# A change to a kernel

A Trainium2 kernel in Tile. Each change is traced through the code before it is run; then its result is given, and at the end why.

## The inputs

From the reference program:

~~~python
D_MODEL = 1024
BATCH = 1
SEQ = 256
DEPTH = 4
GRID_W = 64
CTX_LEN = 256
N_MIXERS = 3
EPS = 1e-6
NEG_INF = -1e30
ROPE_BASE = 10000.0
ADA_STD = 0.02
A_HEADS = 16
A_KV_HEADS = 4
A_HEAD_DIM = 64
A_WINDOW = 128
A_BLOCK = 128
A_WIDTH = A_HEADS * A_HEAD_DIM
A_KV_WIDTH = A_KV_HEADS * A_HEAD_DIM
A_IN = 2 * A_WIDTH + 2 * A_KV_WIDTH
B_HEADS = 8
B_NOPE = 128
B_ROPE = 64
B_VDIM = 128
B_Q_RANK = 256
B_KV_RANK = 128
B_BLOCK = 128
B_WIDTH = B_HEADS * B_VDIM
B_IN = B_Q_RANK + B_KV_RANK + B_ROPE + B_WIDTH
C_HEADS = 4
C_QK_DIM = 128
C_V_DIM = 256
C_QK_WIDTH = C_HEADS * C_QK_DIM
C_WIDTH = C_HEADS * C_V_DIM
C_CONV = 5
C_CHUNK = 128
C_IN = 2 * C_QK_WIDTH + 3 * C_WIDTH + 4 * C_HEADS
F_BIAS = 3.0
DEPTH_2 = 1
ATTN_HEADS = 8
ATTN_HD = 64
ATTN_WIDTH = ATTN_HEADS * ATTN_HD
DILATED_PATTERNS = ((128, 1), (512, 4), (2048, 16))
ATTN_BLOCK = 128
DN_HEADS = 4
DN_KD = 128
DN_VD = 128
DN_QK_WIDTH = DN_HEADS * DN_KD
DN_V_WIDTH = DN_HEADS * DN_VD
CONV_K = 4
DN_CHUNK = 64
def setup_inputs(seed=0):
    out = dict(first_inputs(seed))
    for name, value in second_inputs(seed + 1).items():
        if name != "x":
            out[name + "_2"] = value
    return out
def setup_inputs(seed=0):
    import zlib
    import numpy as np
    out = dict(_drawn_inputs(seed))
    spreads = {}
    factors = {'l0_sink': 8.0,
     'l1_g_qa': 3.266,
     'l3_sink': 8.0,
     'norm1_w_2': 4.444,
     'dt_bias_2': 4.01,
     'dn_norm_w_2': 7.798,
     'b_router_2': 64.0,
     'b1_2': 64.0,
     'b2_2': 64.0,
     'norm2_w_2': 8.0}
    for name, (base, spread) in spreads.items():
        noise = np.random.default_rng([zlib.crc32(name.encode()), seed]).standard_normal(out[name].shape)
        drawn = base * np.exp(spread * noise) if base else spread * noise
        out[name] = jnp.asarray(drawn.astype(out[name].dtype))
    for name, factor in factors.items():
        out[name] = (out[name] * factor).astype(out[name].dtype)
    return out
~~~

## The kernel

This version passes the check below. Parts that the changes do not touch are left out, as marked.

~~~python
from contextlib import ExitStack
import numpy as np
import concourse.bass as bass
import concourse.tile as tile
from concourse import mybir
from concourse._compat import with_exitstack
F32 = mybir.dt.float32
F32R = mybir.dt.float32r
BF16 = mybir.dt.bfloat16
I32 = mybir.dt.int32
AF = mybir.ActivationFunctionType
ALU = mybir.AluOpType
AX = mybir.AxisListType
PSUM = bass.MemoryType.PSUM
# ... lines 15 to 36 left out
def tile_model(ctx: ExitStack, tc: tile.TileContext, A, out):
    nc = tc.nc
    V, S, G, T = nc.vector, nc.scalar, nc.gpsimd, nc.tensor
    const = ctx.enter_context(tc.tile_pool(name="const", bufs=1))
    dram = ctx.enter_context(tc.tile_pool(name="dram", bufs=1, space=bass.MemoryType.DRAM))
    ph1 = ctx.enter_context(ExitStack())
    def right(name, bufs):
        return ph1.enter_context(tc.tile_pool(name=name, bufs=bufs, side="right"))
# ... lines 45 to 52 left out
    ps = psst.enter_context(tc.tile_pool(name="ps", bufs=2, space=PSUM))
# ... lines 54 to 59 left out
    ident = cb[:, 0:128]
# ... lines 61 to 68 left out
    slots = const.tile([128, 64], F32, name="slots")
# ... lines 70 to 84 left out
        V.tensor_tensor(lo, src, hi, op=ALU.subtract)
# ... lines 86 to 99 left out
    def psum(tag, shape=(512,), rows=128, bufs=None):
        if len(shape) == 1:
            return ps.tile([rows, shape[0]], F32, name=tag, tag=tag, bufs=bufs)
        return ps.tile([rows, *shape], F32, name=tag, tag=tag, bufs=bufs)
    def mm(o, l, r, start=True, stop=True):
        return T.matmul(o, l, r, start=start, stop=stop)
    def evac(o, i):
        cnt[0] += 1
        if cnt[0] % 2:
            S.activation(o, i, AF.Copy)
        else:
            V.tensor_copy(o, i)
# ... lines 112 to 125 left out
        V.tensor_tensor(dst, th2, src, op=ALU.mult)
# ... lines 127 to 144 left out
    def quarters(p, ls, chs, start, stop):
        def prod(g):
            return mm(p[32 * g:32 * g + 32, :], ls[g // 2], chs[g // 2][:, g % 2, :], start, stop)
        first = prod(2)
        with tc.issue_after(first.ins), tc.high_priority():
# ... lines 150 to 177 left out
        V.tensor_tensor(m, p, brow, op=ALU.add)
# ... lines 179 to 183 left out
    def mod_cols(m, gpre, nj, pool=None):
        p = psum("ada", (4, 128), bufs=1)
        for q in range(4):
            T.transpose(p[:, q, :], m[:, q * 128:(q + 1) * 128], ident)
# ... lines 188 to 201 left out
    def gate_bcast(m, nj, pool, tag, bufs=None, ptag="t"):
        gs = []
        parts = halves(m)
        for j in range(nj):
            g = pool.tile([128, 1024], F32, name="gateb", tag=tag, bufs=bufs)
            for b in range(2):
                p = psum(ptag)
                spread(p, 128 + 2 * b + j, parts)
                evac(g[:, b * 512:(b + 1) * 512], p)
# ... lines 211 to 230 left out
        for hh in range(2):
# ... lines 232 to 238 left out
    def make_hT(a, b, t, hT):
# ... lines 240 to 242 left out
        for hh in range(2):
            p = psum("t", (4, 128))
            f = tmp.tile([128, 4, 128], F32, name="hf", tag="th")
            for q in range(4):
                k = hh * 4 + q
                T.transpose(p[:, q, :], xn[:, k * 128:(k + 1) * 128], ident)
# ... lines 249 to 265 left out
    def gate_proj(src, n, hT, nt):
# ... lines 267 to 270 left out
        for t in range(0, nt, 2):
# ... lines 272 to 276 left out
            evac(gr, pr)
            for q in range(2):
                T.transpose(p[:, t + q, :], gr[:, q * 128:(q + 1) * 128], ident[0:n, 0:n])
# ... lines 280 to 338 left out
        V.tensor_tensor(b, b, ropeS, op=ALU.mult)
# ... lines 340 to 343 left out
    def first_layer(lp, w_v, w_k):
# ... lines 345 to 347 left out
        def tokens(t):
            nc.sync.dma_start(x[t], A["xin"][t])
            xn = normalised(t, hT)
            for hh in range(2):
                p = psum("t", (4, 128))
                for q in range(4):
                    k = hh * 4 + q
                    T.transpose(p[:, q, :], xn[:, k * 128:(k + 1) * 128], ident)
                for q in range(2):
                    evac(xT[2 * hh + q][:, :, t * 128:(t + 1) * 128], p[:, 2 * q:2 * q + 2])
        def modulation(hh):
# ... lines 359 to 368 left out
            for q in range(4):
                T.transpose(p[:, q, :], m[:, q * 128:(q + 1) * 128], ident)
# ... lines 371 to 390 left out
        for hh in range(2):
# ... lines 392 to 405 left out
    def layer_a(i, need_ctx, hT):
        NQ = 512 if need_ctx else 256
        nj = 2 if need_ctx else 1
        with ExitStack() as st:
# ... lines 410 to 422 left out
            if i == 0:
                hT, pk, pv = first_layer(lp, w_v, w_k)
                nc.sync.dma_start(cr, A["crope"])
                for m in range(2):
                    evac(kTs[m], pk[m])
                for t in range(4):
                    evac(v[:, t, :], pv[t])
            else:
                wv, wk = w_v(), w_k()
            for a in range(2 if i else 0):
                for t in range(2 * a, 2 * a + 2):
                    p = psum("mm", (256,))
                    proj_t(p, t, wv, hT)
                    evac(v[:, t, :], p)
                sl = slice(256 * a, 256 * a + 256)
                for m in range(2):
                    p = psum("mm", (256,))
                    proj_f(p, wk[m], hT, sl)
                    evac(kTs[m][:, sl], p)
# ... lines 442 to 452 left out
            if i == 0:
                nc.sync.dma_start(slots, A["slots"])
            for t in range(8):
# ... lines 456 to 458 left out
                evac(qT, p)
# ... lines 460 to 470 left out
                for hf in range(2):
# ... lines 472 to 506 left out
                    for qt in range(2):
# ... lines 508 to 510 left out
                        for kb in range(4):
                            T.transpose(tp[:, kb, :], e[:, kb * 128:(kb + 1) * 128], ident)
                        evac(pT[:, :, qt * 128:(qt + 1) * 128], tp)
                    if need_ctx:
                        e = es_[ei + 2]
                        tp = psum("t", (4, 128))
                        for qt in range(2):
                            V.tensor_scalar(e[:, qt * 256:(qt + 1) * 256], e[:, qt * 256:(qt + 1) * 256],
                                            den[:, 4 * hf + 2 + qt:4 * hf + 3 + qt], None, ALU.mult)
                            for kb in range(2):
                                T.transpose(tp[:, 2 * kb + qt, :], e[:, qt * 256 + kb * 128:qt * 256 + (kb + 1) * 128], ident)
                        evac(pTc.rearrange("p a b -> p (a b)"), tp.rearrange("p a b -> p (a b)"))
# ... lines 523 to 558 left out
    def layer_b(i, hT):
        scale = 192.0 ** -0.5
        with ExitStack() as st:
# ... lines 562 to 577 left out
            def compress(part, t, w1):
# ... lines 579 to 594 left out
                for q in range(2):
                    T.transpose(tp[:, q, :], an[:, q * 128:(q + 1) * 128], ident)
# ... lines 597 to 620 left out
            for h in range(8):
                if h % 2 == 0:
                    uq = wsplit(A["l1_w_uq"][h // 2], (2, 384))
                    qs = []
                    for j in (2, 0, 1):
# ... lines 626 to 632 left out
                        evac(q, p)
# ... lines 634 to 640 left out
                    for j in range(2):
# ... lines 642 to 648 left out
                        evac(v, p)
# ... lines 650 to 656 left out
                for qt in range(2):
# ... lines 658 to 671 left out
                    for kb in range(4):
                        T.transpose(tp[:, kb, :], e[:, kb * 128:(kb + 1) * 128], ident)
                    evac(pT[:, :, sl], tp)
# ... lines 675 to 690 left out
                for qt in range(2):
                    V.tensor_scalar(e[:, qt * 256:(qt + 1) * 256], e[:, qt * 256:(qt + 1) * 256], rd2[:, qt:qt + 1], None, ALU.mult)
                    for kb in range(2):
                        T.transpose(tp[:, 2 * kb + qt, :], e[:, qt * 256 + kb * 128:qt * 256 + (kb + 1) * 128], ident)
                evac(pTc.rearrange("p a b -> p (a b)"), tp.rearrange("p a b -> p (a b)"))
# ... lines 696 to 711 left out
    def layer_c(i, hT):
        with ExitStack() as st:
# ... lines 714 to 724 left out
            def values(h):
# ... lines 726 to 728 left out
                for t in range(4):
                    p = psum("mm", (256,))
                    proj_t(p, t, wv, hT)
                    evac(va[:, t, 0:256], p)
# ... lines 733 to 760 left out
            for d in range(2):
                for t in range(4):
                    mm(pc[32 * d:32 * d + 32, t * 128:(t + 1) * 128], lf[:, d, t, :], tri[d])
                    mm(pu[32 * d:32 * d + 32, t * 128:(t + 1) * 128], ug[:, d, t, :], ident)
# ... lines 765 to 799 left out
            for q in range(4):
                tp = psum("t", (4, 64))
                for t in range(4):
                    T.transpose(tp[:, t, :], qr[q][:, t, :], ident[0:64, 0:64])
                evac(qc[:, q], tp)
# ... lines 805 to 808 left out
            V.tensor_tensor(adx, ident[0:64, 0:64].unsqueeze(2).to_broadcast([64, 64, 4]),
# ... lines 810 to 814 left out
            evac(alb.rearrange("p a b -> p (a b)"), p)
            for h in range(4):
# ... lines 817 to 840 left out
                for t in range(4):
                    T.transpose(tp[:, t, :], kT[:, t * 128:(t + 1) * 128], ident)
                evac(kt, tp)
# ... lines 844 to 847 left out
                evac(ST, ss)
                hs = lp.tile([128, 4, 256], F32, name="hs", tag="hs", bufs=1)
                for d in range(2):
# ... lines 851 to 861 left out
                    for j, t in enumerate(CHUNK_ORDER[d]):
# ... lines 863 to 869 left out
                        if j < 3:
# ... lines 871 to 877 left out
                            else:
                                evac(Cn, p3)
# ... lines 880 to 905 left out
                for j in range(2):
                    tp = psum("t", (4, 128))
                    for t in range(4):
                        T.transpose(tp[:, t, :], hs[:, t, j * 128:(j + 1) * 128], ident)
# ... lines 910 to 925 left out
    def mixer(hT):
        ring0 = ring_pool(0)
        with ExitStack() as st:
# ... lines 929 to 984 left out
            for h in range(4):
                for j in range(3):
# ... lines 987 to 998 left out
                    for t in range(2):
                        T.transpose(tp[:, t, :], th[:, 256 + t * 128:256 + (t + 1) * 128], ident)
                    evac(tok[j][:, :, h, :], tp)
                    pump(PM)
            for src, act in ((A["w_dz_2"], True), (A["w_av_2"], False)):
                for hh in range(2):
                    w = [wsplit(src[hh, c], (4, 256)) for c in range(2)]
                    for t in range(2):
# ... lines 1007 to 1011 left out
                        else:
                            evac(vat[:, t, hh], p)
# ... lines 1014 to 1037 left out
            for t in range(2):
# ... lines 1039 to 1049 left out
                for j, src in enumerate((k, kb, q, qd)):
                    tp = psum("t", (4, 128))
                    for h in range(4):
                        T.transpose(tp[:, h, :], src[:, h, :], ident)
# ... lines 1054 to 1056 left out
                    evac(f, tp)
# ... lines 1058 to 1065 left out
            idb = ident.unsqueeze(1).to_broadcast([128, 4, 128])
            for l in range(6):
                for t in range(2):
                    am = tmp.tile([128, 4, 128], F32, name="am", tag="th")
                    G.tensor_tensor(am, AT[:, t], lev[:, l].unsqueeze(1).to_broadcast([128, 4, 128]), op=ALU.mult)
                    if l == 0:
                        V.tensor_tensor(DT[:, t], idb, am, op=ALU.subtract)
                        p = psum("s", (4, 128))
                        for h in range(4):
                            T.transpose(p[:, h, :], DT[:, t, h, :], ident)
                        evac(Dm[:, t], p)
# ... lines 1077 to 1093 left out
            for t in range(2):
# ... lines 1095 to 1097 left out
                evac(u[:, t], p)
# ... lines 1099 to 1101 left out
                evac(wT[:, t], p)
            Sst = lp.tile([128, 4, 128], F32, name="Sst", tag="fT")
            vn = lp.tile([128, 2, 4, 128], F32, name="vn", tag="dec")
            for t in range(2):
                po = psum("o", (4, 128), bufs=1)
                for cc in range(2):
                    rs = slice(64 * cc, 64 * cc + 64)
                    first = t == 0 and cc == 0
                    if first:
# ... lines 1111 to 1116 left out
                    for h in range(4):
                        if not first:
                            mm(po[rs, h, :], qdT[:, t, h, rs], Sst[:, h, :], True, False)
                        mm(po[rs, h, :], inT[rs, t, h, rs], vn[rs, t, h, :], first, True)
# ... lines 1121 to 1125 left out
                    if first:
# ... lines 1127 to 1141 left out
                for h in range(4):
                    T.transpose(tp[:, h, :], zz[:, h, :], ident)
                V.tensor_scalar(mixT[1][:, :, t * 128:(t + 1) * 128], tp, smc("dnw"), None, ALU.mult)
            for pr in range(4):
                qk = []
                for j in range(2):
                    p = projT(A["w_aqk_2"][4 * j + pr])
                    y = lp.tile([128, 256], F32, name="aqk", tag=f"aqk{j}", bufs=1)
                    evac(y, p)
# ... lines 1151 to 1153 left out
                for hf in range(2):
                    h0 = 64 * hf
                    pT = lp.tile([128, 2, 256], F32, name="apT", tag="apT", bufs=2)
                    for t in range(2):
# ... lines 1158 to 1170 left out
                        for kb in range(t + 1):
                            T.transpose(tp[:, kb, :], e[:, kb * 128:(kb + 1) * 128], ident)
                        evac(pT[:, 0:t + 1, t * 128:(t + 1) * 128], tp[:, 0:t + 1, :])
# ... lines 1174 to 1180 left out
                evac(mixT[0][:, pr, :], o)
# ... lines 1182 to 1233 left out
    def ring_pool(i):
        return ctx.enter_context(tc.tile_pool(name=f"ring{i}", bufs=RING[i], reuse_waits="tile"))
# ... lines 1236 to 1241 left out
    def wload(at=[0]):
        e, c = order[at[0]]
        t = rings[at[0] % (SPLIT + sum(RING) + 4)].tile([128, 2048], F32, name="w", tag="w")
        at[0] += 1
# ... lines 1246 to 1270 left out
    def prepare():
# ... lines 1272 to 1274 left out
        for p in range(3):
            rs = slice(32 * p, 32 * p + 32)
            S.activation(sel[rs], ident[rs, rs], AF.Copy)
# ... lines 1278 to 1289 left out
    def gate_halves():
# ... lines 1291 to 1294 left out
        evac(g2, p)
    b1fs = []
    def begin_route():
# ... lines 1298 to 1302 left out
        for nm in ("pos", "gate"):
# ... lines 1304 to 1309 left out
        for q in range(4):
            rs = slice(32 * q, 32 * q + 32)
            S.activation(rt["id4"][rs], ident[rs, rs], AF.Copy)
# ... lines 1313 to 1317 left out
        V.tensor_tensor(w, w, a.to_broadcast([128, 8, 32]), op=ALU.mult)
# ... lines 1319 to 1326 left out
    def modulate(dst, src, ks):
        a, b = mods[5][0:2]
        for i, k in enumerate(ks):
            if k % 2:
                S.activation(dst[:, i, :], src[:, i, :], AF.Identity, scale=a[:, k], bias=b[:, k])
            else:
                V.tensor_scalar(dst[:, i, :], src[:, i, :], a[:, k], b[:, k], ALU.mult, ALU.add)
    def logits(t, k0, n, part, lg):
        tp = psum("t", (4, 128))[:, 0:n]
        for q in range(n):
            T.transpose(tp[:, q, :], x[t][:, (k0 + q) * 128:(k0 + q + 1) * 128], ident)
        f = tmp.tile([128, 4, 128], F32, name="xT", tag="rows", bufs=2)[:, 0:n]
        last = k0 + n == 8
        for q in range(0, n, 2):
            evac(f[:, q:q + 2], tp[:, q:q + 2])
        ahead = 8 if t == 0 else 6
        for q in range(n):
# ... lines 1344 to 1348 left out
            if k == ahead - 1:
                s = tmp.tile([128, 512], F32, name="rows", tag="rows", bufs=2)[:, 0:128]
                evac(s, part)
                mm(lg, s, rt["id4"], True, t == 0)
    def choose(t, p, r):
# ... lines 1354 to 1360 left out
        V.tensor_scalar(eq, l, top[:, 3:4], None, ALU.is_equal)
        V.reduce_sum(left, gr, axis=AX.X)
# ... lines 1363 to 1365 left out
        V.tensor_tensor(sel, gr, eq, op=ALU.add)
        rt["top"][t] = top
    def gates(t):
# ... lines 1369 to 1373 left out
        V.tensor_tensor(gr, gr, sel, op=ALU.mult)
        V.reduce_sum(left, gr, axis=AX.X)
        V.reciprocal(left, left)
        V.tensor_scalar(rt["gate"][:, t], gr, left, None, ALU.mult)
# ... lines 1378 to 1399 left out
    def places(t):
        pos, sel = rt["pos"], rt["sel"]
        tri, one = rt["cM"][:, 0:128], rt["cM"][:, 128:256]
# ... lines 1403 to 1406 left out
        V.scalar_tensor_tensor(pos[:, t], p, 1.0, sel[:, t], ALU.add, ALU.mult)
        V.tensor_scalar(pos[:, t], pos[:, t], -1.0, None, ALU.add)
        if t == 0:
            rt["P"] = new_P()
        for j in range(2):
            V.tensor_scalar(rt["P"][:, t, slices(j)], slots, pos[:, t, j:j + 1], None, ALU.is_equal)
# ... lines 1413 to 1417 left out
    def route():
        one, sel = rt["cM"][:, 128:256], rt["sel"]
        rt["pe"] = ctx.enter_context(tc.tile_pool(name="pe", bufs=1, space=PSUM, reuse_waits="tile"))
# ... lines 1421 to 1434 left out
        for i in range(4):
            modulate(x0[:, 2 * i:2 * i + 2], rt["px"][i], (2 * i, 2 * i + 1))
        gates(1)
        return rt["pos"], rt["gate"], num
    def experts(pos, gate, num):
        h = xc
        with ExitStack() as st:
            ep = st.enter_context(tc.tile_pool(name="ep", bufs=1, side="right", reuse_waits="tile"))
# ... lines 1443 to 1445 left out
            def add_b2():
                g2f = ep.tile([128, 1024], F32, name="g2f", tag="yeh")
                tmps = ep.tile([128, 1024], F32, name="tmps", tag="yel")
                for b in range(2):
                    p = gtile()
                    mm(p, ident[:, 64 * b:64 * b + 1].to_broadcast([128, 128]), g2)
                    evac(g2f[:, b * 512:(b + 1) * 512], p)
                g4, gT = [tmps[:, 512 * i:512 * i + 512].rearrange("p (a b) -> p a b", b=128) for i in range(2)]
                V.memset(g4, 0.0)
                for t in range(2):
                    tp = gtile()
                    for c in range(4):
                        V.tensor_copy(g4[:, c, 32 * c:32 * c + 32], gate[:, t])
                        T.transpose(tp[:, c * 128:(c + 1) * 128], g4[:, c], ident)
                    evac(gT.rearrange("p a b -> p (a b)"), tp)
                    for hh in range(2):
# ... lines 1462 to 1465 left out
                        w = ep.tile([128, 512], F32, name="gm", tag="gm")
                        V.tensor_tensor(w, py, g2f[:, sl], op=ALU.mult)
                        V.tensor_tensor(y[:, t, sl], y[:, t, sl], w, op=ALU.add)
            def onehots(P, e, s0=0):
                for t in range(2):
                    at = pos[:, t, e:e + 1]
                    if s0:
                        ats = ep.tile([128, 1], F32, name="ats", tag="ats")
                        V.tensor_scalar(ats, at, -float(s0), None, ALU.add)
                        at = ats
                    V.tensor_scalar(P[:, t], slots, at, None, ALU.is_equal)
            def gather(P, n, dst, ks, ps=None):
                w, first = n * 64, None
                step = min(512 // w, ks[1] - ks[0])
                for k0 in range(ks[0], ks[1], step):
                    p = (gtile() if ps is None else ps).rearrange("p (a b) -> p a b", b=w)
                    for t in range(2):
                        for k in range(k0, k0 + step):
                            i = mm(p[:, k - k0, :], h[:, t, k * 128:(k + 1) * 128], P[:, t, :], t == 0 and k == k0, t == 1 and k == k0 + step - 1)
                            first = first or i
                    modulate(dst[:, k0:k0 + step, :], p, range(k0, k0 + step))
                return first
            def transposed(P, dst):
                p = gtile()
                for t in range(2):
                    T.transpose(p[:, t * 128:(t + 1) * 128], P[:, t], ident)
                evac(dst, p[:, 0:256])
            def slot_gates(P, e, gs):
                p = gtile()
                for j in range(2):
                    for t in range(2):
                        for hh in range(2):
                            mm(p[64 * hh:64 * hh + 64, j:1 + j], P[:, t, slices(j)], gate[:, t, e + j:e + j + 1], t == 0, t == 1)
                V.tensor_copy(gs, p[:, 0:2])
            conds, umss = {}, [ep.tile([128, 3, 512], F32, name=f"ums{i}", tag=f"ums{i}") for i in range(2)]
            def count(e):
                conds[e] = nc.values_load(num[0:1, e:e + 1], min_val=0, max_val=256)
            def announce(after, label):
                with tc.issue_after(after.ins):
                    tc.mark_branch_hint_location(label, "LikelyTaken", [mybir.EngineType.PE])
            def up_proj(w1, hg, xs, k0=0, k1=8):
                for k in range(k0, k1):
                    for b in range(4):
                        i = mm(block(hg, b)[0], xs[:, k, :], w1[k][:, b * 512:(b + 1) * 512], False, k == 7)
                        if k == k0 and b == 0:
                            first = i
                return first
            def swiglu(gate, up, um, rs=slice(0, 128)):
                gm = ep.tile([128, 512], F32, name="gm", tag="gm")[rs]
                V.tensor_scalar(gm, gate, 7.0, None, ALU.min)
                S.activation(um, gm, AF.Sigmoid, scale=1.702)
                V.tensor_tensor(gm, gm, um, op=ALU.mult)
                V.tensor_scalar(um, up, -7.0, 7.0, ALU.max, ALU.min)
                V.scalar_tensor_tensor(um, um, 1.0, gm, ALU.add, ALU.mult)
            def act_T(um):
                tp = gtile()
                aT = ep.tile([128, 4, 128], F32, name="aT", tag="aT")
                for q in range(4):
                    T.transpose(tp[:, q * 128:(q + 1) * 128], um[:, q * 128:(q + 1) * 128], ident)
                evac(aT.rearrange("p a b -> p (a b)"), tp)
                return aT
            def down_proj(aT, e, gs, take):
                p = ytile()
                for kk in range(8):
                    for hh in range(2):
                        i = T.matmul(p[64 * hh:64 * hh + 64, :], aT[:, kk % 4, 64 * (kk // 4):64 * (kk // 4) + 64],
                                     w2_tile(e, kk, hh), start=kk == 0, stop=kk == 7)
                        if kk == hh == 0:
                            announce(i, f"down{e}")
                for hh in range(2):
                    sl = slice(hh * 512, (hh + 1) * 512)
                    rs = slice(64 * hh, 64 * hh + 64)
                    take(sl, p[rs, :], gs[rs], g2[rs])
                return i
            def scatter(gT, ye):
                for t in range(2):
                    for hh in range(2):
                        sl = slice(hh * 512, (hh + 1) * 512)
                        py = ytile()
                        for i, part in enumerate(ye):
                            mm(py, gT[:, t * 128:(t + 1) * 128], part[:, sl], i == 0, i == len(ye) - 1)
                        V.tensor_tensor(y[:, t, sl], y[:, t, sl], py, op=ALU.add)
            def new_P1():
                return ep.tile([128, 512], F32, name="P1", tag="gm")[:, 0:128].rearrange("p (a b) -> p a b", b=64)
            xs1 = ep.tile([128, 8, 64], F32, name="xs1")
            aT1 = xs1[:, 0:4]
            gT1 = xs1[:, 4:8].rearrange("p a b -> p (a b)")
            def half(g):
                return slice(64 * g, 64 * g + 64)
# ... lines 1555 to 1561 stand in the diff
                return up_proj(w1s[e], hgs[g], xs1[:, :, 32 * g:32 * g + 32], k0, k1)
# ... lines 1563 to 1572 stand in the diff
                        r = 64 * hh + 32 * (kk % 2)
                        i = mm(p[r:r + 32, :], aT1[:, kk % 4, 32 * (kk // 4):32 * (kk // 4) + 32],
# ... lines 1575 to 1591 stand in the diff
                    for hh in range(2):
                        sl = slice(hh * 512, (hh + 1) * 512)
                        py = ps[hh]
                        mm(py, gT1[half(hh), t * 128:(t + 1) * 128], ye1[half(hh)])
                        V.tensor_tensor(y[:, t, sl], y[:, t, sl], py, op=ALU.add)
                return first
            xq, gTs, Pq = {0: rt["x0"]}, {}, {0: rt["P"]}
            def prep(q, part):
                if part == 0:
                    Pq[q] = new_P()
                    for j in range(2):
                        onehots(Pq[q][:, :, slices(j)], 2 * q + j)
                    xq[q] = (ep if q % 2 else rt["pool"]).tile([128, 8, 128], F32, name="xq", tag="xq")
                gather(Pq[q], 2, xq[q], (4 * part, 4 * part + 4))
                if part == 1:
                    prepare_sum(q)
            def prepare_sum(q):
                gs = ep.tile([128, 2], F32, name="gsq", tag="gsq", bufs=2)
                slot_gates(Pq[q], 2 * q, gs)
                gTs[q] = (twice(30, F32R) if q == 15 else new_gT(F32R), gs)
                if q < 15:
                    transposed(Pq[q], gTs[q][0])
            def new_gT(dt):
                return ep.tile([128, 256], dt, name="gTq", tag="gTq", bufs=2)
            def twice(e, dt):
                P = new_P()
                for j in range(2):
                    onehots(P[:, :, slices(j)], e)
                gT = new_gT(dt)
                transposed(P, gT)
                return gT
            yes = {}
            def down(e, aT):
                last = e == 30
                if e % 2 == 0:
                    yes[e // 2] = [ep.tile([128, 1024], F32R, name=f"ye{nm}", tag=f"ye{nm}") for nm in ("h" if last else "hl")]
                ys = yes[e // 2]
                gs = gTs[e // 2][1]
                to = slices(e % 2)
                def take(sl, p, gs, g2):
                    w = ep.tile([128, 512], F32, name="gm", tag="gm")[to]
                    V.scalar_tensor_tensor(w, p, gs, g2, ALU.mult, ALU.mult)
                    two_parts(ys[0][to, sl], ys[0][64:128, sl] if last else ys[1][to, sl], w)
                while len(w2s.get(e, ())) < 4:
                    wload()
                return down_proj(aT, e, gs[:, e % 2:e % 2 + 1], take)
            def banks():
                return [pe.tile([128, 512], F32, name=f"hg{g}", tag=f"hg{g}") for g in range(2)]
            def down_others(e, hg=None):
                n, ums, ps = conds[e], umss[e % 2], banks()
                with tc.If(n > 64, label=f"down{e}"):
                    if hg is not None:
                        mm(hg[:, 0, 0:1], ident, ident[:, 0:1])
                    announce(down_more(e, 1, 0, ums[:, 0], ps), f"down{e}.1")
                    with tc.If(n > 96, label=f"down{e}.1"):
                        announce(down_more(e, 1, 1, ums[:, 0], ps), f"down{e}.2")
                        with tc.If(n > 128, label=f"down{e}.2"):
                            for j in (2, 3):
                                for g in range(2):
                                    down_more(e, j, g, ums[:, j - 1], ps)
# ... lines 1652 to 1658 stand in the diff
                        announce(up_more(e, ps, 1), f"up{e}.2")
# ... lines 1660 to 1666 stand in the diff
            def prepare_end():
                fr = ep.tile([1, 1024], F32, name="fr", tag="yeh")
                nc.sync.dma_start(fr, A["fnorm"])
                g2f = ep.tile([128, 1024], F32, name="g2f", tag="yel")
                fn = rt["pool"].tile([128, 1024], F32, name="fn", tag="xq")
                for hh in range(2):
                    sl = slice(hh * 512, (hh + 1) * 512)
                    p = gtile()
                    mm(p, ident[:, 64 * hh:64 * hh + 1].to_broadcast([128, 128]), g2)
                    evac(g2f[:, sl], p)
                    p = gtile()
                    mm(p, ident[0:1, 0:1].to_broadcast([1, 128]), fr[:, sl])
                    S.activation(fn[:, sl], p, AF.Copy, scale=32.0)
                return g2f, twice(31, F32), fn
            nxt = rt["hg"]
            for e in range(32):
                hg = nxt
                while len(w1s.get(e, ())) < 8:
                    wload()
                if e == 0:
                    count(0)
                up_others(e)
                up_proj(w1s[e], hg, xq[e // 2][:, :, slices(e % 2)])
                if e == 0:
                    prepare_sum(0)
                um = ep.tile([128, 512], F32, name="um", tag="um")
                swiglu(hg[:, 0], hg[:, 1], um)
                nxt = pe.tile([128, 2, 512], F32, name="hg", tag="hg") if e < 31 else None
                if e == 0:
                    aT = act_T(um)
                else:
                    last = down(e - 1, aT)
                    with tc.issue_after(last.ins):
                        aT = act_T(um)
                    down_others(e - 1, nxt)
                if e < 31:
                    count(e + 1)
                    i = bias(e + 1, nxt)
                    announce(i, f"up{e + 1}")
                    with tc.issue_after(i.ins):
                        if e < 30:
                            prep(e // 2 + 1, e % 2)
                        if e and e % 2 == 0:
                            scatter(gTs.pop(e // 2 - 1)[0], yes.pop(e // 2 - 1))
                if e:
                    if e == 20:
                        add_b2()
                    if e == 30:
                        ends = prepare_end()
            g30, gs = gTs.pop(15)
            g2f, gT, fn = ends
            few = ep.tile([128, 8], F32, name="few")
            ms = [few[:, 2 * t:2 * t + 2] for t in range(2)]
            yn = ep.tile([128, 2, 512], F32, name="yn", tag="xq")
            rs = [few[:, 4 + t:5 + t] for t in range(2)]
            def squares(t, hh):
                dump = ep.tile([128, 512], F32, name="fdump", tag="gm")
                S.activation(dump, y[:, t, hh * 512:(hh + 1) * 512], AF.Square, accum_out=ms[t][:, hh:hh + 1])
                if hh == 1:
                    rstd2(rs[t], ms[t])
            def times_fn(t):
                V.tensor_tensor(yn[:, t], y[:, t, 0:512], fn[:, 0:512], op=ALU.mult)
            while len(w2s.get(31, ())) < 4:
                wload()
            def prod(hh, kks, p):
                for kk in kks:
                    i = mm(p[half(kk % 2), :], aT[:, kk % 4, half(kk // 4)], w2_tile(31, kk, hh), kk < 2, kk > 5)
                return i.ins
            def finish(hh, ts):
                sl = slice(hh * 512, (hh + 1) * 512)
                for t in ts:
                    mm(sums[2 * hh + t], gT[:, t * 128:(t + 1) * 128], yl[:, hh], False, True)
                    i = V.tensor_tensor(y[:, t, sl], y[:, t, sl], sums[2 * hh + t], op=ALU.add)
                    if hh == 1:
                        squares(t, 1)
                return i.ins
            ps = [ytile() for _ in range(2)]
            prod(0, range(8), ps[0])
            hg = rt["pe"].tile([128, 2, 512], F32, name="hg", tag="hg")
            sums = [hg[:, 0], hg[:, 1], gtile(), gtile()]
# ... lines 1747 to 1749 left out
            yl = ep.tile([128, 2, 512], F32, name="yl", tag="yeh")
            V.scalar_tensor_tensor(yl[:, 0], ps[0], gs[:, 1:2], g2f[:, 0:512], ALU.mult, ALU.mult)
            i = prod(1, range(4), ps[1])
# ... lines 1753 to 1756 left out
            with tc.issue_after(prod(1, range(4, 8), ps[1])):
                finish(0, (1,))
            down_others(31)
            i = V.scalar_tensor_tensor(yl[:, 1], ps[1], gs[:, 1:2], g2f[:, 512:1024], ALU.mult, ALU.mult)
# ... lines 1761 to 1783 left out
def _consts():
    f = np.float32
    ident = np.eye(128, dtype=f)
# ... lines 1787 to 1790 left out
    ropeC = np.cos(ang)[:, idx].T.astype(f)
    ropeS = np.sin(ang)[:, idx].T.astype(f)
# ... lines 1793 to 1798 left out
    consts = np.concatenate([ident, selg], axis=1)
# ... lines 1800 to 1818 left out
    return {"consts": consts, "crope": crope, "maskA": maskA, "cC": cC, "cH": cH,
            "cM": np.concatenate([1 - ge, np.ones((128, 128), f)], axis=1),
            "slots": np.broadcast_to(np.arange(64).astype(f), (128, 64))}
def _layout(inp):
# ... lines 1823 to 1830 left out
    def cols(v):
        return v.reshape(-1, 128).T
# ... lines 1833 to 1867 left out
    for hh in range(2):
# ... lines 1869 to 1943 left out
~~~

## The check

Each version is built for the chip and then run in the instruction-level simulator with its race detector on. The run must end, and the outputs must be finite and agree with the reference within bounds. A version can fail by a data race, a semaphore race, a deadlock, NaN or inf, wrong values, a read of memory that it has not written, or a refusal by the build. The simulator fills memory that was never written with NaN and refuses most reads of bytes that still belong to an earlier tile. Tile gives a tile its slot at its first write; tiles of one tag take their slots in the order in which the code first writes them, while other ready work may be reordered; a deadlock over slots is found when the kernel is built.

## Change 1, to the kernel above

~~~diff
--- before.py
+++ after.py
@@ -1555,7 +1555,19 @@
             def gather_more(e, j, ps):
                 P1 = new_P1()
                 onehots(P1, e, 64 * j)
-                return gather(P1, 1, xs1, (0, 8), ps)
+                for t in range(2):
+                    for f in range(2):
+                        i = mm(ps[1][half(f), :], P1[:, t], h[:, t, 512 * f:512 * f + 512], t == 0, t == 1)
+                        if t == f == 0:
+                            first = i
+                xr = ep.tile([128, 512], F32, name="xr", tag="gm")
+                evac(xr, ps[1])
+                for f in range(2):
+                    tp = ps[f].rearrange("p (a b) -> p a b", b=64)
+                    for q in range(4):
+                        T.transpose(tp[:, q, :], xr[half(f), q * 128:(q + 1) * 128], ident[half(f), half(f)])
+                    modulate(xs1[:, 4 * f:4 * f + 4, :], tp, range(4 * f, 4 * f + 4))
+                return first
             def up_more(e, hgs, g, k0=0, k1=8):
                 if k0 == 0:
                     bias(e, hgs[g])
@@ -1563,10 +1575,20 @@
             def act_more(hgs, g, um):
                 swiglu(hgs[g][0:64], hgs[g][64:128], um[half(g)], half(g))
             def down_more(e, j, g, um, ps):
+                P1 = new_P1()
+                for t in range(2):
+                    at = ep.tile([128, 1], F32, name="ats", tag="ats")
+                    V.tensor_scalar(at, pos[:, t, e:e + 1], -float(64 * j + 32 * g), None, ALU.add)
+                    for i in range(2):
+                        V.tensor_scalar(P1[:, t, 32 * i:32 * i + 32], slots[:, 0:32], at, gate[:, t, e:e + 1], ALU.is_equal, ALU.mult)
                 tp = ps[0]
                 for q in range(4):
                     T.transpose(tp[:, q * 64:(q + 1) * 64], um[half(g), q * 128:(q + 1) * 128], ident[half(g), half(g)])
                 evac(aT1.rearrange("p a b -> p (a b)"), tp[:, 0:256])
+                for t in range(2):
+                    for hh in range(2):
+                        mm(tp[half(hh), 256 + t * 128:384 + t * 128], P1[:, t], ident)
+                evac(gT1, tp[:, 256:512])
                 p = ps[1]
                 for kk in range(8):
                     for hh in range(2):
@@ -1575,17 +1597,6 @@
                                w2_tile(e, kk, hh), kk < 2, kk > 5)
                         if kk == hh == 0:
                             first = i
-                P1 = new_P1()
-                for t in range(2):
-                    at = ep.tile([128, 1], F32, name="ats", tag="ats")
-                    V.tensor_scalar(at, pos[:, t, e:e + 1], -float(64 * j + 32 * g), None, ALU.add)
-                    for i in range(2):
-                        V.tensor_scalar(P1[:, t, 32 * i:32 * i + 32], slots[:, 0:32], at, gate[:, t, e:e + 1], ALU.is_equal, ALU.mult)
-                tp = ps[0]
-                for t in range(2):
-                    for hh in range(2):
-                        mm(tp[half(hh), t * 128:(t + 1) * 128], P1[:, t], ident)
-                evac(gT1, tp[:, 0:256])
                 ye1 = ep.tile([128, 512], F32, name="ye1", tag="gm")
                 V.tensor_tensor(ye1, p, g2, op=ALU.mult)
                 for t in range(2):
@@ -1652,7 +1663,7 @@
             def up_others(e):
                 n, ums, ps = conds[e], umss[e % 2], banks()
                 with tc.If(n > 64, label=f"up{e}"):
-                    announce(gather_more(e, 1, ps[1]), f"up{e}.1")
+                    announce(gather_more(e, 1, ps), f"up{e}.1")
                     up_more(e, ps, 0)
                     act_more(ps, 0, ums[:, 0])
                     with tc.If(n > 96, label=f"up{e}.1"):
@@ -1660,7 +1671,7 @@
                         act_more(ps, 1, ums[:, 0])
                         with tc.If(n > 128, label=f"up{e}.2"):
                             for j in (2, 3):
-                                gather_more(e, j, ps[1])
+                                gather_more(e, j, ps)
                                 for g in range(2):
                                     up_more(e, ps, g)
                                     act_more(ps, g, ums[:, j - 1])
~~~

### Trace

1. Hunks in order.
- Hunk 1, `gather_more`: the call to `gather` goes. In its place come four matmuls into `ps[1][half(f), :]`, a new tile `xr` (tag `gm`), one `evac`, eight transposes into `ps[0]` and `ps[1]`, and two `modulate` calls into `xs1`.
- Hunk 2, `down_more`: `P1` (tag `gm`) and `ats` are built first. The `P1` matmuls go to `ps[0]` columns 256:512, and `evac(gT1, ...)` comes before the down-projection loop.
- Hunk 3: the old `P1` and `gT1` block after the loop is removed.
- Hunks 4 and 5: `up_others` passes the pair `ps` in place of `ps[1]`.

2. New matmuls in hunk 1: shapes and values. `P1[:, t]` is [128 tokens, 64 slots] and stationary. `h[:, t, 512*f:512*f+512]` is [128, 512] and moving. The output is [64, 512] fp32, 2048 bytes, one bank, starting at partition 0 or 64. So `ps[1][64f+s, c] = sum over t of h[token at slot s, 512f+c]`. Both operands are SBUF and were operands of the old matmul with roles swapped. The shapes are legal.

3. Do the two groups in bank `hg1` clear each other's bits? The order is (t0,f0) start, (t0,f1) start, (t1,f0) add, (t1,f1) add. The Trainium skill, "PSUM — Partial Sum Buffer", states that a first matmul clears bits over the bank only on the quadrants it writes, and that groups in different quadrants are independent. f0 writes quadrants 0-1 and f1 writes quadrants 2-3. All four matmuls contract over 128 rows, so they differ in column tile only. The sums are whole.

4. Does tag `gm` run out of slots with `xr`? The pool is `ep` with `bufs=1`, and no printed `gm` tile passes `bufs`, so the tag has one slot. `P1` is written by `onehots` and read only by the four matmuls. `xr` is first written by `evac(xr, ps[1])`, which needs those matmuls anyway. `xr` is last read by the eighth transpose. The next `gm` tile comes from `swiglu` in `act_more`. The lifetimes P1, xr, gm follow one another, so no cycle forms. `xr` is [128, 512] fp32, the size the tag already has, so space does not grow. With `s0` equal to 64, 128 or 192, `onehots` uses `ats` as before.

5. Transposes in hunk 1: values. For f=0, q=0, `xr[0:64, 0:128]` with `ident[0:64, 0:64]` gives [128 features 0..127, 64 slots] in `ps[0]` columns 0:64. For q=3 it gives features 384..511 in columns 192:256. For f=1, q=0, `xr[64:128, 0:128]` holds features 512..639, which is k=4. For q=3 it is k=7. `modulate(xs1[:, 4f:4f+4], tp, range(4f, 4f+4))` reads `src[:, i, :]` for i = 0..3 only, which are the columns just written, with `a[:, k]` for the right k. The rearrange yields 8 blocks, and blocks 4..7 are unread. The result equals the old `dst[:, k, slot]`. `xr` is fully written, since both halves of `ps[1]` were.

6. Do two row tiles meet in one bank? The same page warns that TensorE writes from different row tiles must not hit one bank together. The f=0 transposes use rows 0:64 and write `ps[0]`. The f=1 transposes use rows 64:128 and write `ps[1]`. These are two live tiles, hence two banks. The earlier TensorE writes to `ps[1]` are separated from the f=1 transposes by the chain matmul, `evac(xr, ps[1])`, transpose reading `xr`.

7. What next writes those banks? `up_more(e, ps, 0)` starts with `bias(e, hgs[0])` into `ps[0]`, which now held transposes. `modulate` reads `ps[0]` on VectorE and ScalarE. Tile orders accesses of two engines to one bank of a tile, so `bias` follows those reads, which follow the transposes. The body of `bias` is left out. `up_proj` adds with start False onto what `bias` leaves. `ps[1]` is rewritten by `bias(e, hgs[1])` only in `up_more(e, ps, 1)`, after `modulate` has read it. For j=2 and j=3, the new writes to `ps[1]` and `ps[0]` follow the `swiglu` reads of the previous `act_more` through the same tracking. Those results already sit in `ums`, so nothing live is overwritten.

8. Hunk 2: the moved `P1` and the single `gm` slot. The previous `gm` tile is either `w` in `take` or `ye1` of the previous `down_more`. Both have all their readers earlier in the code. `P1` is now read by four matmuls before the loop, and `ye1` is written after the loop. The order is P1 then ye1, as before, with a wider gap. `pos`, `gate` and `slots` are written long before. `P1[:, t, 0:32]` and `[32:64]` are both written, so all 64 columns are covered.

9. Does the earlier write of `gT1` clobber anything the loop reads? `aT1 = xs1[:, 0:4]` covers columns 0:256 of `xs1`, and `gT1 = xs1[:, 4:8]` covers 256:512. The loop reads `aT1[:, kk % 4, ...]`: kk=0 is block 0, kk=3 is block 3, kk=7 is block 3. It never reaches blocks 4..7. The gathered `xs1` was consumed by `up_more` within `up_others`, and no `up_more` runs inside `down_others`. The previous call's scatter matmuls read `gT1` before this write, under tile tracking. The ranges are disjoint.

10. Bank `ps[0]` in hunk 2. The transposes, from row tile `half(g)`, fill columns 0:256. Then `evac(aT1..., tp[:, 0:256])` runs. Then come matmuls with 128 rows into columns 256+128t to 384+128t: t=0 gives 256:384 and t=1 gives 384:512, each for partitions 0:64 and 64:128. That covers all of `tp[:, 256:512]`, which `evac(gT1, ...)` reads. Could the matmuls overlap the transposes or the first `evac`, the columns now being disjoint? Tile's tracker serializes two engines on one bank within a tile regardless of columns. The matmuls therefore wait for the `evac`, which waits for the transposes. Each matmul is start and stop, so clearing bits harms no open group, and it clears no data.

11. Waits lost with hunk 3. The removed block sat between the down loop (into `ps[1]`) and the scatter matmul `mm(py, gT1[half(hh), ...], ye1[half(hh)])`. For hh=0 that writes `ps[0]` from rows 0:64. It reads `gT1`, so it follows `evac(gT1)`, the last reader of `ps[0]`. For hh=1 it writes `ps[1]` from rows 64:128 and reads `ye1`, made from the finished `p`. The two row tiles use two banks. The loop's groups (`r` = 0, 32, 64, 96, one quadrant each) are unchanged.

12. The `announce` argument. `first` in `gather_more` is set at t=f=0 and is a TensorE matmul with `.ins`, as before. `down_more` still returns the first loop matmul. `issue_after` adds only a queue-order edge for the hint.

13. Weighing. No step found a certain fault. Values match the old gather up to exact one-hot selection and transposition, and the `gm` lifetimes stay serial. The riskiest new access is the 128-row matmul into `ps[0][:, 256:512]` beside the row-tiled transposes. It is closed by `evac(aT1.rearrange("p a b -> p (a b)"), tp[:, 0:256])`, which stands between them on the same bank. A PSUM bank conflict is the residual risk. The forecast is a pass.

Verdict before the run: it passes the check (chance of passing: 80 in 100).

### Result

The version passed the check.

## Why change 1 passed

A near version failed with a data race:

~~~text
PsumBankConflict: PSUM bank conflict (core 0): PE WRITE(hg0_15403) and the earlier PE WRITE(hg0_15403) both use PSUM bank 5, partitions 0-31, and nothing orders them: the earlier instruction is PE instruction #6899 and engine PE is only synchronized with PE instructions through #6895. PSUM collision: two Tensor Engine matmuls from different row tiles (stationary operands at SBUF partitions 0 and 64, tiling mode 64x128) write the same PSUM bank quadrant (partitions 0-127 and 0-127) without ordering. The PE array runs different row tiles of one tiling mode concurrently; on trn2 this is NRT error 1004 (PSUM_COLLISION) at 4 or more fp32 columns per matmul and silently wrong sums at 1-2 columns.
[cut]
~~~

From that version to this one:

~~~diff
--- before.py
+++ after.py
@@ -1563,9 +1563,9 @@
                 xr = ep.tile([128, 512], F32, name="xr", tag="gm")
                 evac(xr, ps[1])
-                tp = ps[0].rearrange("p (a b) -> p a b", b=64)
                 for f in range(2):
+                    tp = ps[f].rearrange("p (a b) -> p a b", b=64)
                     for q in range(4):
-                        T.transpose(tp[:, 4 * f + q, :], xr[half(f), q * 128:(q + 1) * 128], ident[half(f), half(f)])
-                modulate(xs1, tp, range(8))
+                        T.transpose(tp[:, q, :], xr[half(f), q * 128:(q + 1) * 128], ident[half(f), half(f)])
+                    modulate(xs1[:, 4 * f:4 * f + 4, :], tp, range(4 * f, 4 * f + 4))
                 return first
             def up_more(e, hgs, g, k0=0, k1=8):
~~~

The riskiest place is the eight transposes in `gather_more`. For `f=0` the operands `xr[half(f), ...]` and `ident[half(f), half(f)]` start at partition 0, for `f=1` at partition 64, so these are two row tiles, and each writes PSUM partitions 0-127. The deciding rule comes from the Trainium skill, "PSUM — Partial Sum Buffer": different row tiles must not write one bank at the same time, and software has to keep them apart. The message states the same rule.

The line that keeps it right is `tp = ps[f].rearrange("p (a b) -> p a b", b=64)` inside the `f` loop: `f=0` fills columns 0:256 of `ps[0]` (`hg0`), `f=1` columns 0:256 of `ps[1]` (`hg1`), one bank each.

The near version set `tp = ps[0].rearrange(...)` once and wrote `tp[:, 4 * f + q, :]`, all 512 columns of `hg0`, with only queue order between the halves. Its message names two PE writes to `hg0_15403`, bank 5, from SBUF partitions 0 and 64, likely an `f=1` transpose against `f=0` transpose #6899. At 64 fp32 columns the message's range gives error 1004 on trn2. Neither version's chip run is shown.

The trace in hindsight. Step 6 decided it: the `f=0` transposes from rows 0:64 go to `ps[0]`, the `f=1` ones from rows 64:128 to `ps[1]`, "two live tiles, hence two banks". Step 13 ranked the matmuls into `ps[0][:, 256:512]` as riskiest; the near version shows the transposes of step 6 were the place where a fault was met. Step 7 rested on the left-out body of `bias`, and step 8's list of earlier `gm` tiles cannot be checked for `down_others(31)`, since lines just before that call are left out. The pass settles, for the simulator and on the branches that ran, the residual bank conflict of step 13, and the build settles the single `gm` slot of steps 4 and 8.

To carry over. When a change adds transposes or matmuls whose operands start at different SBUF partitions (0 and 64), list the PSUM tile and output partitions of each: disjoint columns of one bank do not separate row tiles, while a PSUM tile per row tile, or a dependent read by another engine between them, does.
